# A change to a kernel

A Trainium2 kernel in raw Bass. Each change is traced through the code before it is run; then its result is given, and at the end why.

## The inputs

From the reference program:

~~~python
D_MODEL = 1024
BATCH = 1
SEQ = 256
DEPTH = 2
N_MIXERS = 2
HEAD_DIM = 64
N_HEADS = D_MODEL // HEAD_DIM
ATTN_WIDTH = N_HEADS * HEAD_DIM
ROPE_THETA = 10000.0
NORM_EPS = 1e-6
NSA_KV_HEADS = 2
NSA_GROUP = N_HEADS // NSA_KV_HEADS
NSA_KV_WIDTH = NSA_KV_HEADS * HEAD_DIM
NSA_BRANCHES = 3
CMP_LEN = 32
CMP_STRIDE = 16
CMP_HIDDEN = 256
SLC_LEN = 64
SLC_TOP = 16
WIN_LEN = 512
NSA_IN = ATTN_WIDTH + 6 * NSA_KV_WIDTH + ATTN_WIDTH + NSA_BRANCHES * N_HEADS
SLC_Q_BLOCK = 32
WIN_Q_BLOCK = 128
DIL_PATTERNS = ((128, 1), (512, 4), (2048, 16))
DIL_GROUP_HEADS = (N_HEADS - 2 * (N_HEADS // 3), N_HEADS // 3, N_HEADS // 3)
DIL_IN = 4 * ATTN_WIDTH
DIL_Q_BLOCK = 32
CHUNK = 64
Q_BLOCK = 128
NEG_INF = -1e30
LN_EPS = 1e-5
RMS_EPS = 1e-6
MLA_HEADS = 8
MLA_Q_RANK = 384
MLA_KV_RANK = 256
MLA_NOPE = 64
MLA_ROPE = 32
MLA_V = 64
SWA_HEADS = 8
SWA_KV_HEADS = 2
SWA_WINDOW = 128
SWA_LEFT_CHUNKS = SWA_WINDOW // CHUNK
FOX_HEADS = 8
CK_HEADS = 8
CK_LEFT_CHUNKS = 8
def setup_inputs(seed=0):
    out = dict(first_inputs(seed))
    for name, value in second_inputs(seed + 1).items():
        if name != "x":
            out[name + "_2"] = value
    return out
def setup_inputs(seed=0):
    import zlib
    import numpy as np
    out = dict(_drawn_inputs(seed))
    spreads = {}
    factors = {'norm_g': 4.83,
     'ada_b': 4.11,
     'nsa_pe_k': 8.0,
     'nsa_pe_v': 8.0,
     'nsa_ck_w1': 3.87,
     'nsa_ck_w2': 3.81,
     'ab_q_norm_2': 8.0,
     'ab_kv_norm_2': 8.0,
     'ab_sinks_2': 8.0,
     'cd_rel_bias_2': 7.991}
    for name, (base, spread) in spreads.items():
        noise = np.random.default_rng([zlib.crc32(name.encode()), seed]).standard_normal(out[name].shape)
        drawn = base * np.exp(spread * noise) if base else spread * noise
        out[name] = jnp.asarray(drawn.astype(out[name].dtype))
    for name, factor in factors.items():
        out[name] = (out[name] * factor).astype(out[name].dtype)
    return out
~~~

## The kernel

This version passes the check below. Parts that the changes do not touch are left out, as marked.

~~~python
from contextlib import ExitStack
import numpy as np
import concourse.bass as bass
from concourse import mybir
P = 128
D = 1024
T = 256
NT = T // P
KT = D // P
H = 16
DH = 64
HALF = DH // 2
SLOTS = 2
SLOT = 3072
ADA_W = 512
ADA_K = KT // 2
EARLY = (2, 0, 3, 1)
LATE_BLOCKS = ((0, 4), (0, 5), (1, 2), (1, 3), (1, 0), (1, 1), (1, 4), (1, 5))
LATE_NSA = 6
NSA_C, NSA_W = 8, 358
# ... lines 21 to 23 left out
OUT_C, OUT_W, OUT_K = 4, 512, KT // 2
LATE = len(LATE_BLOCKS)
# ... lines 26 to 58 left out
    def done(self, ins, sem=None):
# ... lines 60 to 69 left out
class Signals:
    def __init__(self, ctx, nc, stage, names):
        self.s = {n: ctx.enter_context(nc.semaphore(f"{stage}_{n}")) for n in names.split()}
# ... lines 73 to 79 left out
def two_stacks(nc, a, out):
    with ExitStack() as ctx:
        def sem(name):
            return ctx.enter_context(nc.semaphore(name))
        def stage(name, names):
            return Signals(ctx, nc, name, names)
        at_byte = [-(-nc.sbuf_base // 32) * 32]
        place = {}
        def sb(name, shape, dt=F32, over=None, skip=0):
            size = -(-4 * int(np.prod(shape[1:])) // 32) * 32
            if over is None:
                place[name] = at_byte[0]
                at_byte[0] += size
                assert at_byte[0] <= nc.sbuf_top, (name, at_byte[0], nc.sbuf_top)
            else:
                place[name] = place[over] + skip
            return nc.alloc_sbuf_tensor_at(name, list(shape), dt, offset=place[name])
# ... lines 97 to 99 left out
        hTh = sb("hTh", [P, KT, T], F32R)
        u = sb("u", [P, NT, 4 * D])
        qT = sb("qT", [P, 8, T])
        kT = sb("kT", [P, 8, T])
        q2T = sb("q2T", [P, 8, T])
        ring = sb("ring", [P, SLOTS, SLOT])
        whi = [sb("whi0", [P, SLOT], F32R), sb("whi1", [P, SLOT], F32R, over="qT")]
        wlo = [sb("wlo0", [P, SLOT], F32R), sb("wlo1", [P, SLOT], F32R, over="qT", skip=4 * SLOT)]
        scr = sb("scr", [P, 4, SW + 2])
        probT = sb("probT", [P, 4, SW])
        hTl = sb("hTl", [P, KT, T], F32R, over="scr")
        hidr = sb("hidr", [P, 2, 256], over="probT", skip=2048)
        sil = sb("sil", [P, 2, T], over="u")
        act = sb("act", [P, 2, T], over="u", skip=4 * 2 * T)
        acth = sb("acth", [P, 2, T], F32R, over="u", skip=8 * 2 * T)
        actl = sb("actl", [P, 2, T], F32R, over="u", skip=12 * 2 * T)
        hT2 = sb("hT2", [P, KT, 2, T], F32R, over="u", skip=16 * 2 * T)
        gsum = sb("gsum", [P, 2, T], over="u", skip=16 * 2 * T + 8 * KT * T)
        oTl = sb("oTl", [P, OUT_K, T], F32R, over="q2T", skip=4 * OUT_K * T)
        out_lo1 = sb("out_lo1", [P, OUT_K * OUT_W], F32R, over="rotk")
        out_hi3 = sb("out_hi3", [P, OUT_K * OUT_W], F32R, over="u")
        out_lo3 = sb("out_lo3", [P, OUT_K * OUT_W], F32R, over="u", skip=24576)
        tab = sb("tab", [P, TAB_W])
        mod0 = sb("mod0", [P, 3 * D])
        cTh = sb("cTh", [P, 5, T], F32R, over="mod0")
        cTl = sb("cTl", [P, 5, T], F32R, over="mod0", skip=4 * 5 * T)
# ... lines 126 to 140 left out
        ones = sb("ones", [P, P])
# ... lines 142 to 153 left out
        G = [ctx.enter_context(nc.psum_tensor(f"G{i}", [P, 512], F32)) for i in range(4)]
        S = [ctx.enter_context(nc.psum_tensor(f"S{i}", [P, 512], F32)) for i in range(2)]
        TB = [ctx.enter_context(nc.psum_tensor(f"T{i}", [P, 512], F32)) for i in range(2)]
        SB = [S, G[0:2]]
# ... lines 158 to 174 left out
        q_gain, kv_gain = small[:, 0:384], small[:, 384:640]
        sinks, forget = small[:, 640:648], small[:, 648:656]
        csil = small[:, 656:656 + KT]
# ... lines 178 to 183 stand in the diff
        sc_flat = kT[:, 4:6, :].rearrange("p a t -> p (a t)")[:, 0:NT * H * NCMP]
        sc = sc_flat.rearrange("p (h n) -> p h n", n=NCMP)
        pcT = kT[0:8 * NCMP, 6:8, :].rearrange("p a t -> p (a t)").rearrange("p (b c) -> p b c", b=4)
        flat = tmp[:].rearrange("p a b -> p (a b)")
        score_cols = kT[:, 6:8, :].rearrange("p a t -> p (a t)")
        landed = [sem(f"slot{i}_landed") for i in range(SLOTS)]
# ... lines 190 to 197 left out
        bias8_free = sem("bias8_free")
        dve_step, act_step, pool_step = sem("dve_step"), sem("act_step"), sem("pool_step")
# ... lines 200 to 206 stand in the diff
        out_ready, shared_ready, item_done = sem("out_ready"), sem("shared_ready"), sem("item_done")
        proj = {n: stage(n, "full taken") for n in ("nsa_in", "dil_in", "ab_in", "uq", "ukv", "cd_in")}
        outp = stage("outp", "full taken")
        ffn = [stage(f"ffn{i}", "gu_hi gu_lo dn_hi dn_lo gu_full gate_sum up_sum silu_done hidden high act_ready tiles alpha_set") for i in range(2)]
        att = stage("att", "scores maxes probs turns turned pv outs")
        nsa_s = stage("nsa", "pos_turned pos_taken cmp_copied cmp_sub cmp_summed kc_ready blocks hidden hidden_act hid_turned hid_taken hid8 kv_full kcT_ready vbd scored cmp_exp cmp_prob cmp_turned cmp_taken cmp_out cmp_added added rot_ready keys_ready gates_exp v_ready")
        dil_s = stage("dil", "rot_ready lse_in lse_out v_ready share gated")
        ab_s = stage("ab", "c_ready nope rot_ready v_ready squared sink_in sink_exp")
        cd_s = stage("cd", "f_in f_exp f_ln f_ready cum aug_ready v_ready")
# ... lines 216 to 224 left out
        for name, count in (("nsa_in", NSA_C), ("w1", 2), ("late", LATE_NSA + 2), ("nsa_out", OUT_C),
                            ("dil_in", 2 * DIL_C), ("late_gate", 2 * (LATE - LATE_NSA)), ("dil_out", OUT_C), ("ab_in", AB_C), ("uq", 1), ("ukv", 1),
# ... lines 227 to 229 left out
            if name not in ("w1", "late", "late_gate"):
# ... lines 231 to 235 left out
        late_item = [first["late"] + i for i in range(LATE_NSA + 2)] + [first["late_gate"] + i for i in range(2 * (LATE - LATE_NSA))]
        def shared_late(c):
            return 2 <= c < LATE_NSA
        def late_part(c, half):
            return 2 * c + half + 1 if c < 2 else c + 3 if c < LATE_NSA else LATE_NSA + 2 * (c - LATE_NSA) + half + 3
        near_raw = [sb("near0", [P, ADA_K, ADA_W], over="wlo0"), sb("near1", [P, ADA_K, ADA_W], over="hTh")]
        near = sb("near", [P, ADA_K, ADA_W], over="whi0")
        w1_early = [u[:, :, 1792:2816].rearrange("p t (k w) -> p t k w", k=4), tok[:].rearrange("p t (k w) -> p t k w", k=4)]
        w1_early_landed = [sem("w1_0_landed"), sem("w1_1_landed")]
        early_raw = [sb(f"early{i}", [P, ADA_K, ADA_W], over=o, skip=s)
                     for i, (o, s) in enumerate([("u", 8192 * q) for q in range(4)] * 2)]
        def out_high(item):
            half = OUT_K * OUT_W // 2
# ... lines 249 to 252 left out
        def out_low(item):
            half = OUT_K * OUT_W // 2
            part = (wlo[0], out_lo1, wlo[1], out_lo3)[item]
            return [part[:, 0:half], part[:, half:2 * half]]
        def out_tile(parts, k):
            return parts[k // 2][:, (k % 2) * OUT_W:(k % 2 + 1) * OUT_W]
        OUT_BANK = ((0, 1), (3, 2))
# ... lines 260 to 269 left out
        def wait_landed(eng, n, more=0):
            eng.wait_ge(landed[n % SLOTS], more * 16 + 16 * (n // SLOTS + 1))
# ... lines 272 to 279 left out
        NSA_OUT_LOW = LATE_NSA - 2 + OUT_QUARTERS - 1
        def split_done(name, item):
            return NSA_OUT_LOW + 2 * APART.index(name) + item + 1 + (1 if name == "cd_out" else 0)
# ... lines 283 to 288 left out
        def released(n):
            if n in late_item:
                return late["part"], late_item.index(n) + 1
# ... lines 292 to 302 left out
                return lo_done, part0[name] + m + 3
            if name in HALVED:
                return lo_done, part0[name] + 2 * m + 2
# ... lines 306 to 312 stand in the diff
            for half in range(half0, 2):
                n = late_item[late_part(c, half) - 1]
                wait_landed(pe, n)
                w = tiles_of(n, ADA_K, ADA_W)
# ... lines 317 to 333 stand in the diff
        SHARED = ("nsa_rot", "dil_rot", "ab_rot", "cd_rot")
        drawn0, drawn_n = {}, 0
        def plan_turn(name, groups, split=False):
            turns[name] = (groups, *turn_n, split)
            turn_n[0] += len(groups)
            turn_n[1] += sum(len(takes) for g, (_, takes) in enumerate(groups) if name not in SHARED or g % 2 == 0)
# ... lines 340 to 350 left out
        def turned_all(name):
            groups, _, t0, l0, split = turns[name]
            return (turn["low"], l0 + len(groups)) if split else (turn["taken"], t0 + sum(len(takes) for _, takes in groups))
# ... lines 354 to 356 left out
        def of_tile(groups, t):
            return [(g, group) for g, group in enumerate(groups) if t is None or g // TILE_GROUPS == t]
# ... lines 359 to 364 left out
        def turn_src(name, g, take):
            rows, cols, dst, n = take
            return turn_bank(name, g)[rows[0]:rows[1], cols[0]:cols[1]].rearrange("p (n c) -> p n c", n=n)[:, :, P - dst.shape[2]:]
        def turn_pe(pe, name, ready=None, tile=None, only=None):
            groups, _, t0, l0, split = turns[name]
            for g, (srcs, takes) in of_tile(groups, tile) if only is None else ((only, groups[only]),):
# ... lines 371 to 375 left out
                elif name not in SHARED and g >= 2 and turn_bank(name, g) is turn_bank(name, g - 2):
                    pe.wait_ge(*((turn["low"], l0 + g - 1) if split else (turn["taken"], t0 + (g - 1) * len(takes))))
                for n, (src, width) in enumerate(srcs):
                    ins = pe.transpose(turn_bank(name, g)[0:width, n * P:(n + 1) * P], src, ident)
                ins.then_inc(turn["turned"], 1)
        def turn_act(act_, name, tile=None, only=None):
            groups, g0 = turns[name][0:2]
            for g, (srcs, takes) in of_tile(groups, tile) if only is None else ((only, groups[only]),):
                if name in SHARED and g % 2 == 1:
                    continue
                act_.wait_ge(turn["turned"], g0 + g + 1)
                for take in takes:
                    act_.copy(take[2], turn_src(name, g, take)).then_inc(turn["taken"], 1)
# ... lines 389 to 394 left out
        def weave_turn(pe, name, k):
            if k >= 2:
                pe.wait_ge(woven["taken"], woven0[name] + k - 1)
            for b, (src, width) in enumerate(woven_groups[name][k][0]):
                ins = pe.transpose(G[3 - k % 2][0:width, b * P:(b + 1) * P], src, ident)
            ins.then_inc(woven["turned"], 1)
        def weave_draw(dve, name, k):
            dve.wait_ge(woven["turned"], woven0[name] + k + 1)
            rows, cols, dst, n = woven_groups[name][k][1][0]
            dve.tensor_copy(dst, G[3 - k % 2][rows[0]:rows[1], cols[0]:cols[1]].rearrange("p (n c) -> p n c", n=n)).then_inc(woven["taken"], 1)
        def turn_low(dve, name, tile=None, only=None):
            groups, _, t0, _, _ = turns[name]
            for g, (srcs, takes) in of_tile(groups, tile) if only is None else ((only, groups[only]),):
                dve.wait_ge(turn["taken"], t0 + g + 1)
                rows, cols, dst, n = takes[0]
# ... lines 410 to 443 left out
        def att_pe(pe, name, behind=None, after=None, bank_free=None):
# ... lines 445 to 460 left out
            for p in range(pairs + 2):
                if p < pairs:
# ... lines 463 to 467 left out
                    for q, k, bank in two:
                        pe.matmul(bank[:, P:SW], q[:, P:T], k[:, 0:T], start=True, stop=True).then_inc(att["scores"], 1)
# ... lines 470 to 487 left out
        def att_dve(dve, tl, name, bias_of, scale_of, take, sink=None, between=None, behind=None):
# ... lines 489 to 491 left out
            for p in range(n // 2 + 2):
                for i in (2 * p, 2 * p + 1):
                    if i < n:
# ... lines 495 to 497 left out
                        s, bank, bias, h = scr[:, i % 4, :], SB[p % 2][i % 2], bias_of(i), i % H
# ... lines 499 to 509 left out
                if sink is not None and 2 * p < n and sink(2 * p) is not None:
                    rows = slice(2 * p, 2 * p + 2)
                    dve.wait_ge(att["maxes"], 2 * (b0 + 2 * p + 2))
                    done(TT(den[:, rows, :], negmax[:, rows, :], over(sinks[:, 2 * p - 8:2 * p - 6], 2, NT), ALU.add), ab_s["sink_in"])
                if p >= 2:
                    dve.wait_ge(att["pv"], b0 + 2 * p - 2)
                    o, jobs_of = att_outs(name, p - 2), slice(2 * p - 4, 2 * p - 2)
                    rows = slice((2 * p - 4) % H, (2 * p - 4) % H + 2)
                    summed = o[:, :, :, DH:DH + 1]
                    if sink is not None and sink(2 * p - 4) is not None:
                        dve.wait_ge(ab_s["sink_exp"], p - 5)
                        summed = den[:, rows, :].unsqueeze(3)
# ... lines 522 to 525 left out
        def att_act(act_, name, sink=lambda i: False, between=None, behind=None):
            n, b0 = len(att_jobs[name]), att_base[name]
            def copies(p):
                for j in (2 * p - 2, 2 * p - 1):
                    act_.wait_ge(att["turns"], b0 + j + 1)
                    if j >= 4:
                        act_.wait_ge(att["pv"], b0 + j - 3)
                    act_.copy(probT[:, j % 4, :], TB[j % 2][:, 0:SW]).then_inc(att["turned"], 1)
            for p in range(n // 2 + 1):
                if p == n // 2 - 1:
                    copies(p)
                for i in (2 * p, 2 * p + 1):
                    if i < n:
                        act_.wait_ge(att["maxes"], 2 * (b0 + i) + 2)
                        h, s = i % H, scr[:, i % 4, :]
                        act_.activation(s[:, 1:1 + P], s[:, 1:1 + P], ACT.Exp, bias=negmax[:, h, 0:1], scale=-1.0).then_inc(att["probs"], 1)
# ... lines 542 to 545 left out
                if p >= 1:
                    if p != n // 2 - 1:
                        copies(p)
                    if sink(2 * p - 2):
                        rows = slice(2 * p - 2, 2 * p)
                        act_.wait_ge(ab_s["sink_in"], p - 4)
                        act_.activation(den[:, rows, :], den[:, rows, :], ACT.Exp).then_inc(ab_s["sink_exp"], 1)
# ... lines 553 to 610 left out
        def _(sp):
            def fetch(n, src, cols):
                if n >= SLOTS:
                    sp.wait_ge(*released(n - SLOTS))
                sp.dma_start(slot_of(n, cols), src).then_inc(landed[n % SLOTS], 16)
            def group(name, srcs, cols):
# ... lines 617 to 619 left out
                if count > 2 * SLOTS:
                    with sp.Fori(1, count // SLOTS) as i:
                        for j in range(SLOTS):
# ... lines 623 to 625 left out
                            sp.dma_start(slot_of(n0 + j, cols), srcs[i * SLOTS + j]).then_inc(landed[(n0 + j) % SLOTS], 16)
# ... lines 627 to 630 left out
            for b, block_of in enumerate(EARLY):
                if b >= 2:
                    sp.wait_ge(early["part"], b - 1)
# ... lines 634 to 641 left out
            for half in range(2):
                at = slice(half * NSA_HALF, (half + 1) * NSA_HALF)
                sp.dma_start(third_raw[:, at], a["nsa_w_in"][2][:, at]).then_inc(landed[0], 16)
            def fetch_w1(i):
                sp.dma_start(w1_early[i], a["cmp_w1"][i].rearrange("p (t k w) -> p t k w", t=2, k=4)).then_inc(w1_early_landed[i], 16)
            for n in range(2, NSA_C):
                if n > 2:
                    fetch(n, a["nsa_w_in"][n], KT * NSA_W)
                if n == 2:
                    sp.wait_ge(early["full"], len(EARLY))
# ... lines 652 to 700 left out
        def _(pool):
            pool.memset(cb[:], 0.0).then_inc(consts_set, 1)
            pool.memset(mhalf[:], -0.5).then_inc(consts_set, 1)
            pool.memset(ones[:], 1.0).then_inc(consts_set, 1)
# ... lines 705 to 769 left out
            def high_quarter(quarter):
                n, w = first["nsa_out"], OUT_K * OUT_W // 4
                if quarter == 0:
                    pool.wait_ge(landed[n % 2], 16 * (n // 2 + 1))
# ... lines 774 to 785 left out
            def split_item(name):
                pool.wait_ge(used, split0[name] - 1)
                for item in range(2):
                    n = first[name] + item
                    pool.wait_ge(landed[n % 2], 16 * (n // 2 + 1))
# ... lines 791 to 854 left out
        def _(pe):
# ... lines 856 to 859 left out
            def gemm_chunk(name, st, m, j, w, n_k=KT, between=None):
                pe.wait_ge(lo_done, m * (2 if name in HALVED else 1) + (part0[name] + 1))
                wh, wl = (part[j % 2][:, 0:n_k * w].rearrange("p (k w) -> p k w", k=n_k) for part in (whi, wlo))
                for t in range(NT):
# ... lines 864 to 870 left out
                    ins.then_inc(st["full"] if t == 0 else used, 1)
# ... lines 872 to 875 left out
            def gemm(name, st, count, w, before, turn_name, ready, banks_free=None, between=None, behind=None):
# ... lines 877 to 894 left out
                chunk_part(0, 0, range(KT)).then_inc(st["full"], 1)
# ... lines 896 to 901 left out
                chunk_part(1, 0, range(turn_after, KT)).then_inc(st["full"], 1)
# ... lines 903 to 918 left out
            def wide(name, st, k0, k_n, w, free):
# ... lines 920 to 922 left out
                for t in range(NT):
                    for half in range(2):
# ... lines 925 to 929 left out
                        ins.then_inc(st["full"] if (t, half) != (1, 1) else used, 1)
# ... lines 931 to 989 left out
            def project_out(i, name, half_ready, all_ready, next_turn, next_ready, early=True):
                l0 = turns[f"o{i}"][3]
                def item(n, t, low_):
                    half, late_half = n // 2, n % 2
                    bank = G[OUT_BANK[half][t]]
# ... lines 995 to 1018 left out
                item(1, 0, 3).then_inc(outp["full"], 1)
                item(2, 0, 3)
                item(3, 0, 3).then_inc(outp["full"], 1)
                item(1, 1, 4).then_inc(outp["full"], 1)
# ... lines 1023 to 1025 left out
                item(3, 1, 4).then_inc(outp["full"], 1)
# ... lines 1027 to 1041 left out
            for b in range(len(EARLY)):
                bank = S[b % 2]
# ... lines 1044 to 1048 left out
                ins.then_inc(early["part"], 1)
# ... lines 1050 to 1055 left out
                pe.wait_ge(early["summed"], b + 1)
                at = EARLY[b] * ADA_W
                pe.matmul(early_bank[b][:], ones[:], mod0[:, at:at + ADA_W], start=True, stop=True).then_inc(early["full"], 1)
# ... lines 1059 to 1067 left out
                if b % 2 == 1:
                    for t in range(NT):
                        pe.wait_ge(early["taken"], 2 * (b // 2) + t + 1)
# ... lines 1071 to 1075 left out
            for m in range(NSA_C):
                if m >= 2:
                    pe.wait_ge(st["taken"], 2 * (m - 1))
                if m < 2:
                    first_products(m, 0, 1).then_inc(st["full"], 1)
# ... lines 1081 to 1131 left out
            def compressed_scores():
                pe.wait_ge(nsa_s["kcT_ready"], 4)
                pe.wait_ge(nsa_s["vbd"], 2)
                for pr in range(H // 2):
                    g, j = pr // 4, pr % 4
                    ins = pe.matmul(G[3][32 * j:32 * j + 32, g * T:(g + 1) * T], kc2[:, g, :], q2T[:, pr, :], start=True, stop=True)
                ins.then_inc(nsa_s["scored"], 1)
            def compressed_scores_turn():
                pe.wait_ge(nsa_s["cmp_copied"], 1)
                for t in range(NT):
                    for g in range(2):
                        at = (2 * t + g) * P
                        ins = pe.transpose(G[3][:, at:at + P], score_cols[:, g * T + t * P:g * T + (t + 1) * P], ident)
# ... lines 1145 to 1156 left out
            def nsa_behind(p):
                if p == 0:
                    wait_turned(pe, "nsa_rot")
                    compressed_kv()
# ... lines 1161 to 1170 stand in the diff
                    if p == 2:
                        pe.wait_ge(nsa_s["cmp_sub"], 1)
# ... lines 1173 to 1191 stand in the diff
                wh, wl = (part[j][:, 0:DIL_K * DIL_W].rearrange("p (k w) -> p k w", k=DIL_K) for part in (whi, wlo))
                for k in range(DIL_K):
                    if t == 0 and k % 2 == 0:
                        pe.wait_ge(lo_done, m * 2 + (part0["dil_in"] + 1 + k // 2))
                    kk, ts = j * DIL_K + k, slice(t * P, (t + 1) * P)
                    ins = split_products(G[2 * block + t][:], hTh[:, kk, ts], hTl[:, kk, ts], wh[:, k, :], wl[:, k, :],
# ... lines 1198 to 1204 left out
            dil_item(1, 1, 0, 0).then_inc(st["full"], 1)
# ... lines 1206 to 1210 left out
            def dil_block(b, block):
                pe.wait_ge(st["taken"], b * 2 - 2)
                for j in range(2):
                    for t in range(NT):
# ... lines 1215 to 1217 left out
                        elif j == 1:
                            ins.then_inc(st["full"], 1)
# ... lines 1220 to 1227 left out
                turn_pe(pe, "dil_rot", rotated, only=g)
            pe.wait_ge(proj["dil_in"]["taken"], 2 * DIL_C)
# ... lines 1230 to 1240 stand in the diff
                if p == 2:
# ... lines 1242 to 1255 stand in the diff
            project_out(1, "dil_out", (out_ready, 3), (out_ready, 4), "x0", norm_tiles(2), early=False)
            def latents_turn():
# ... lines 1258 to 1299 left out
            def decay_behind(m):
                if m == CD_C - 1:
# ... lines 1302 to 1304 left out
                    pe.matmul(S[0][:, 8:16], ones[:], f[:, 0:8], start=False, stop=True).then_inc(cd_s["cum"], 1)
# ... lines 1306 to 1322 left out
        def _(sc_e):
# ... lines 1324 to 1329 left out
            def high(name, q, j, cols, halves=(0, 1)):
                n0, k0 = first[name], split0[name]
                n = n0 + j
                sc_e.wait_ge(landed[n % 2], q * 16 + 16 * (n // 2 + 1))
                early = name in ("dil_in", "ab_in") and isinstance(q, int) and (q, j) == (0, 0)
                if not early and (not isinstance(q, int) or k0 + 2 * q + j >= 2):
                    sc_e.wait_ge(used, q * 2 + (k0 + j - 1))
                raw = third_raw if name == "nsa_in" and (q, j) == (1, 0) else ring[:, n % 2, 0:cols]
                if name in HALVED:
                    for half in halves:
                        if early:
                            sc_e.wait_ge(used, k0 - (1 if (name, half) == ("ab_in", 1) else 2))
                        at = slice(half * cols // 2, (half + 1) * cols // 2)
                        sc_e.copy(whi[(k0 + j) % 2][:, at], raw[:, at]).then_inc(hi_done, 1)
                else:
                    sc_e.copy(whi[(k0 + j) % 2][:, 0:cols], raw).then_inc(hi_done, 1)
            def high_out(name, item, halves=(0, 1)):
                n = first[name] + item
                sc_e.wait_ge(landed[n % 2], 16 * (n // 2 + 1))
                raw, parts = ring[:, n % 2, 0:OUT_K * OUT_W], out_high(item)
                if item in (1, 3):
                    for half in halves:
                        at = half * OUT_K * OUT_W // 2
                        ins = sc_e.copy(parts[half], raw[:, at:at + OUT_K * OUT_W // 2])
                        if item == 3 or half == 1:
                            ins.then_inc(hi_done, 1)
                else:
                    sc_e.copy(whi[1][:, 0:OUT_K * OUT_W], raw).then_inc(hi_done, 1)
            def take_chunk(name, st, q, j, w, silu=False):
                at = q * (2 * w) + j * w
                for t in range(NT):
                    if t == 0:
                        sc_e.wait_ge(st["full"], q * 2 + j + 1)
# ... lines 1363 to 1367 left out
                    else:
                        sc_e.copy(dst, bank_of(name, j, t)[:, 0:w]).then_inc(st["taken"], 1)
# ... lines 1370 to 1413 left out
            def early_high(j, half):
                n, at = first["cd_in"] + j, slice(half * KT * CD_W // 2, (half + 1) * KT * CD_W // 2)
                sc_e.wait_ge(landed[n % 2], 16 * (n // 2 + 1))
# ... lines 1417 to 1420 left out
                sc_e.copy(whi[j][:, at], ring[:, n % 2, at]).then_inc(hi_done, 1)
# ... lines 1422 to 1438 left out
            def take_wide(name, st, at, w, behind=None):
                for t in range(NT):
                    for half in range(2):
                        n = 2 * t + half
                        if n < 3:
                            sc_e.wait_ge(st["full"], n + 1)
                        else:
                            sc_e.wait_ge(used, split0[name] + 1)
                        sc_e.copy(u[:, t, at + half * w:at + (half + 1) * w], G[n][:, 0:w]).then_inc(st["taken"], 1)
                    if behind is not None:
                        behind(t)
            def ffn_act(name, turn_name, st):
                n0, k0 = first[name], split0[name]
                gu, dn = slice(0, 2 * KT * P), slice(2 * KT * P, 3 * KT * P)
                def high_gu(q, b, peeled=False):
                    sc_e.wait_ge(landed[b], q * 16 + 16 * (n0 // 2 + 1))
# ... lines 1455 to 1458 left out
                    sc_e.copy(whi[b][:, gu], ring[:, b, gu]).then_inc(st["gu_hi"], 1)
                def high_dn(q, b):
                    sc_e.wait_ge(used, q * 2 + (k0 + b - 1))
                    sc_e.copy(whi[b][:, dn], ring[:, b, dn]).then_inc(st["dn_hi"], 1)
# ... lines 1463 to 1465 left out
                def high_act(q, b):
                    sc_e.wait_ge(st["hidden"], q * 2 + b + 1)
                    sc_e.copy(acth[:, b, :], act[:, b, :]).then_inc(st["high"], 1)
# ... lines 1469 to 1493 left out
            def nsa_take(m):
# ... lines 1495 to 1498 left out
                for t in range(NT):
                    if t == 0:
                        sc_e.wait_ge(proj["nsa_in"]["full"], m + 1)
                    else:
                        sc_e.wait_ge(used, split0["nsa_in"] + m + 1)
                    bank, lo, hi = G[(m % 2) * 2 + t], max(z_lo, 0), min(z_hi, NSA_W)
                    if lo > 0:
                        sc_e.copy(u[:, t, at:at + lo], bank[:, 0:lo])
                    if hi < NSA_W:
                        sc_e.copy(u[:, t, at + hi:at + NSA_W], bank[:, hi:NSA_W])
                    sc_e.activation(u[:, t, at + lo:at + hi], bank[:, lo:hi], ACT.Silu).then_inc(proj["nsa_in"]["taken"], 1)
            def hidden_act(v):
                sc_e.wait_ge(nsa_s["hidden"], 2 * v + 2)
                sc_e.copy(hidr[:, v, :], S[v][:, 0:256]).then_inc(nsa_s["hidden_act"], 1)
            def first_high(c, half):
                if half == 0:
                    sc_e.wait_ge(w1_early_landed[c], 16)
                else:
                    sc_e.wait_ge(*((w1_early_landed[0], 32), (landed[1], 16))[c])
                at = slice(half * NSA_HALF, (half + 1) * NSA_HALF)
                sc_e.copy(whi[c][:, at], ring[:, c, at]).then_inc(hi_done, 1)
# ... lines 1520 to 1540 left out
            sc_e.copy(peT[:], TB[0][:, 0:32].rearrange("p (v c) -> p v c", v=2)).then_inc(nsa_s["pos_taken"], 1)
# ... lines 1542 to 1560 left out
            def late_copies(p):
                if p == 2:
                    sc_e.wait_ge(nsa_s["cmp_sub"], 1)
                    sc_e.activation(sc[:], sc[:], ACT.Exp).then_inc(nsa_s["cmp_exp"], 1)
# ... lines 1565 to 1572 stand in the diff
                    turn_act(sc_e, "o0", only=0)
                    turn_act(sc_e, "o0", only=1)
                    high_out("nsa_out", 1, (1,))
            def near_scale(c, k):
                if k == 0:
                    sc_e.wait_ge(near_landed[c % 2], 16 * (c // 2))
                    if c > 2:
                        sc_e.wait_ge(item_done, c - 2)
                sc_e.activation(near[:, k, :], near_raw[c % 2][:, k, :], ACT.Copy, scale=cb[:, k, 0:1]).then_inc(near_scaled, 1)
            def near_quarters(i):
                for c in range(2, LATE_NSA):
                    if 0 <= i - 2 * LATE_AT[c] + 4 < ADA_K:
# ... lines 1585 to 1590 stand in the diff
            def dil_high(b, j):
                high("dil_in", b, j, DIL_K * DIL_W)
            def dil_take(b, t, block, silu):
                if t == 0:
                    sc_e.wait_ge(proj["dil_in"]["full"], b + 1)
# ... lines 1596 to 1600 left out
                else:
                    sc_e.copy(dst, G[2 * block + t][:]).then_inc(proj["dil_in"]["taken"], 1)
# ... lines 1603 to 1619 left out
                    dil_high(b, j)
                    dil_take(b - 1, j, (b - 1) % 2, b - 1 >= z_from)
            for t in range(NT):
# ... lines 1623 to 1633 stand in the diff
            att_act(sc_e, "dil", between=lse_weights, behind=dil_copies)
            sc_e.wait_ge(dil_s["share"], 1)
            for g in range(3):
                cols = slice(offs[g] * DH, offs[g + 1] * DH)
                if g == 2:
                    turn_act(sc_e, "o1", only=0)
                    turn_act(sc_e, "o1", only=1)
                    sc_e.wait_ge(dil_s["gated"], 1)
                ins = sc_e.activation(tok[:, 1, cols], tok[:, 1, cols], ACT.Copy, scale=share[:, 1, g:g + 1])
                if g > 0:
                    ins.then_inc(shared_ready, 1)
            project_out(1, "dil_out", "dil")
            def latent_squares():
                sc_e.wait_ge(proj["ab_in"]["taken"], 4)
                for i, (lo, w) in enumerate(((0, 384), (384, 256))):
# ... lines 1649 to 1658 left out
            for t in range(NT):
                sc_e.copy(qcat[:, t, :].rearrange("p (h d) -> p h d", h=8)[:, :, 0:DH],
                         u[:, t, 1536:2304].rearrange("p (h d) -> p h d", h=8)[:, :, 0:DH]).then_inc(ab_s["nope"], 1)
            def keys_nope(t):
                sc_e.wait_ge(proj["ukv"]["taken"], 2 * t + 2)
                sc_e.copy(kcat[:, t, :].rearrange("p (h d) -> p h d", h=8)[:, :, 0:DH],
# ... lines 1665 to 1690 left out
        def _(dve):
# ... lines 1692 to 1707 left out
            def moments(src, t, pieces, layer_norm, eps):
                for c, piece in enumerate(src):
# ... lines 1710 to 1729 left out
            def ada_norm(i, mod, t):
# ... lines 1731 to 1736 left out
                for half, sig in enumerate((norm["half"], norm["ready"])):
# ... lines 1738 to 1763 left out
            def low_out(name, item):
# ... lines 1765 to 1767 left out
                if item == 3:
                    for half in range(2):
                        at = half * OUT_K * OUT_W // 2
                        dve.wait_ge(hi_done, part + half)
                        TT(lo[half], raw[:, at:at + OUT_K * OUT_W // 2], hi[half].bitcast(F32), ALU.subtract).then_inc(lo_done, 1)
                else:
                    dve.wait_ge(hi_done, part)
                    TT(wlo[1][:, 0:OUT_K * OUT_W], raw, whi[1][:, 0:OUT_K * OUT_W].bitcast(F32), ALU.subtract).then_inc(lo_done, 1)
            def project_out(i, name, gatev, between, finish, turn_name, ahead=None):
# ... lines 1777 to 1784 left out
                def evict(n, t, half):
                    dve.wait_ge(outp["full"], 4 * i + n + 1)
# ... lines 1787 to 1905 left out
            def early_sum(b, meanwhile=None):
                dve.wait_ge(early["part"], b + 1)
                part = mod0[:, EARLY[b] * ADA_W:(EARLY[b] + 1) * ADA_W]
                TT(part, part, S[b % 2][:], ALU.add).then_inc(early["summed"], 1)
                if meanwhile is not None:
                    meanwhile()
                dve.wait_ge(early["full"], b + 1)
# ... lines 1913 to 1990 left out
            def compressed_kv():
                dve.wait_ge(nsa_s["kv_full"], 1)
                for g in range(2):
                    for odd in range(2):
                        rows = slice(odd * DH, (odd + 1) * DH)
                        done(dve.tensor_copy(kc2[rows, g, odd * NCMP:(odd + 1) * NCMP], G[3][rows, g * NCMP:(g + 1) * NCMP]), nsa_s["kcT_ready"])
# ... lines 1997 to 1999 left out
            def compressed_max():
# ... lines 2001 to 2004 left out
                for t in range(NT):
                    part = slice(t * H * NCMP, (t + 1) * H * NCMP)
                    turned = G[3][:, t * T:(t + 1) * T].rearrange("p (r w) -> p r w", r=H // 2)[:, :, 0:2 * NCMP]
# ... lines 2008 to 2026 left out
            def take_gated(p, o, summed, r):
                branch, q = 1 + p // (H // 2), p % (H // 2)
                done(dve.reciprocal(r.unsqueeze(3), summed))
# ... lines 2030 to 2040 left out
            def late_steps(i):
                if i % 2 == 1 and i // 2 in LATE_AT:
                    late_sum(dve, LATE_AT.index(i // 2), G[3])
                if i in (27, 29, 31):
                    low_quarter((i - 27) // 2)
            def low_quarter(quarter):
                n, w = first["nsa_out"], OUT_K * OUT_W // OUT_QUARTERS
                dve.wait_ge(*((hi_done, part0["nsa_out"] + 1) if quarter == 3 else (item_done, LATE_NSA - 2 + quarter + 1)))
# ... lines 2049 to 2052 left out
            def woven(p):
                if p == 0:
                    compressed_kv()
                elif p == 1:
                    compressed_max()
                elif p == 3:
                    compressed_prob()
                elif p in OUT_AT:
                    compressed_out(OUT_AT.index(p))
                elif p == 15:
# ... lines 2063 to 2066 left out
                elif p == H:
# ... lines 2068 to 2077 left out
            gate_heads(12, 16, out_ready)
            dve.wait_ge(hi_done, part0["nsa_out"] + 2)
            for half in range(2):
# ... lines 2081 to 2087 stand in the diff
                ada_norm(1, mod1, t)
            def behind_turns(low_of):
                def between(half):
# ... lines 2091 to 2099 left out
            group = [g for g, n in enumerate(group_heads) for _ in range(n)]
            late_sum(dve, LATE_NSA, G[3])
# ... lines 2102 to 2104 left out
            def group_weights(i):
                if i % 2 == 1 and i // 2 in LATE_DIL:
                    late_sum(dve, LATE_NSA + LATE_DIL.index(i // 2), G[3])
# ... lines 2108 to 2111 left out
            def dil_steps(p):
# ... lines 2113 to 2115 left out
                elif p == 7:
# ... lines 2117 to 2124 left out
            def weight_pair(p, summed):
                pair_ = by_pair[:, 2 * p:2 * p + 2, :]
                done(TT(pair_.unsqueeze(3), pair_.unsqueeze(3), summed, ALU.mult))
# ... lines 2128 to 2136 left out
            def take_shared(p, o, summed, r):
                if p >= H // 2 - 2:
                    weight_pair(p, summed)
# ... lines 2140 to 2143 left out
                set_gated(p, o, summed, r, dil_s["gated"] if p == H // 2 - 1 else None)
            dve.wait_ge(proj["dil_in"]["taken"], 2 * DIL_C)
            attention("dil", lambda i: table(f"dil{group[i]}"), take_shared, between=group_weights,
                      behind=dil_steps)
# ... lines 2148 to 2154 stand in the diff
                    low("ab_in", 0, 1, KT * AB_W, (1,))
                squared_var(1, t)
                dve.wait_ge(norm["rstd"], 2 * 2 + t + 1)
                for half, sig in enumerate((norm["half"], norm["ready"])):
# ... lines 2159 to 2170 left out
            for i, (lo, w, gain) in enumerate(latents):
# ... lines 2172 to 2336 left out
~~~

## The check

Each version is built for the chip and then run in the instruction-level simulator with its race detector on. The run must end, and the outputs must be finite and agree with the reference within bounds. A version can fail by a data race, a semaphore race, a deadlock, NaN or inf, wrong values, a read of memory that it has not written, or a refusal by the build. The simulator fills memory that was never written with NaN and refuses most reads of bytes that still belong to an earlier tile.

## Change 1, to the kernel above

~~~diff
--- before.py
+++ after.py
@@ -178,6 +178,7 @@
         mod1 = bias8
         third_raw = bias8[:, 0:KT * NSA_W]
         squares = glse[:, 7, 0:4]
+        late_rows = sb("late_rows", [P, 2, ADA_W], over="hTh", skip=4 * KT // 2 * T)
         a2 = u[:, 0, 2864:2864 + 4 * T].rearrange("p (v g t) -> p v g t", v=2, g=2)
         blkT = u[:, 1, 2864:2864 + 1024].rearrange("p (v c w) -> p v c w", v=2, c=16)
         vbd = rotk[0:8 * NCMP, :, 512:1024]
@@ -200,7 +201,7 @@
         early_landed = [sem(f"early{m}_landed") for m in range(4)]
         near_landed, near_scaled = [sem("near0_landed"), sem("near1_landed")], sem("near_scaled")
         gains_loaded = sem("gains_loaded")
-        early, late = stage("ada_early", "part summed full taken"), stage("ada_late", "part summed full taken")
+        early, late = stage("ada_early", "part summed full taken"), stage("ada_late", "part summed full taken landed")
         norm = stage("norm", "var rstd ready half resid squared meaned mean centered")
         turn = stage("turn", "turned taken low drawn")
         woven = stage("woven", "turned taken")
@@ -306,7 +307,7 @@
             return lo_done, part0[name] + m + 1
         def branch_out(q):
             return tmp[:, 1, (q % 2) * 256:(q % 2 + 1) * 256].rearrange("p (j t d) -> p j t d", j=2, t=NT)
-        OUT_AT, LATE_AT, LATE_DIL = (6, 8, 10, 12), (2, 4, 7, 9, 11, 13), (-1, 2)
+        OUT_AT, LATE_AT, FULL_AT, LATE_DIL = (6, 8, 10, 12), (2, 4, 7, 9, 11, 13), (9, 13), (-1, 2)
         late_dst = [(mod0 if stack == 0 else mod1)[:, b * ADA_W:(b + 1) * ADA_W] for stack, b in LATE_BLOCKS]
         def late_parts(pe, c, bank):
             half0 = 1 if shared_late(c) else 0
@@ -317,17 +318,26 @@
                 for k in range(ADA_K):
                     ins = pe.matmul(bank[32 * k:32 * k + 32, :], cb[:, half * ADA_K + k, :], w[:, k, :], start=(half == half0), stop=(half == 1))
                 ins.then_inc(late["part"], 1)
-        def late_full(pe, c, bank):
-            pe.wait_ge(late["summed"], c + 1)
-            pe.matmul(bank[:], ones[:], late_dst[c], start=True, stop=True).then_inc(late["full"], 1)
+        LATE_GROUPS = (range(0, 4), range(4, LATE_NSA), range(LATE_NSA, LATE))
+        def late_full(pe, n, bank):
+            for j, c in enumerate(LATE_GROUPS[n]):
+                pe.wait_ge(late["summed"], c + 1)
+                ins = pe.matmul(bank[32 * j:32 * j + 32, :], ones[:, 0:32], late_dst[c], start=True, stop=True)
+            ins.then_inc(late["full"], 1)
         def late_sum(dve, c, bank):
             dve.wait_ge(late["part"], late_part(c, 1))
             if shared_late(c):
                 dve.wait_ge(item_done, c - 1)
             dve.tensor_tensor(late_dst[c], late_dst[c], bank[:], ALU.add).then_inc(late["summed"], 1)
-        def late_take(act_, c, bank):
-            act_.wait_ge(late["full"], c + 1)
-            act_.copy(late_dst[c], bank[:]).then_inc(late["taken"], 1)
+        def late_take(act_, n, bank):
+            rows = 32 * len(LATE_GROUPS[n])
+            act_.wait_ge(late["full"], n + 1)
+            act_.copy(late_rows[0:rows, n % 2, :], bank[0:rows, :]).then_inc(late["taken"], 1)
+        def late_spread(act_, n, k):
+            j, i = k // 4, k % 4
+            if k == 0:
+                act_.wait_ge(late["taken"], n + 1)
+            act_.dma_start(late_dst[LATE_GROUPS[n][j]][32 * i:32 * i + 32, :], late_rows[32 * j:32 * j + 32, n % 2, :]).then_inc(late["landed"], 16)
         TILE_GROUPS = D // P // 4
         turns = {}
         turn_n = [0, 0, 0]
@@ -1161,10 +1171,11 @@
                 elif p == 1:
                     compressed_scores()
                 elif p == 5:
-                    pe.wait_ge(late["taken"], 2)
+                    pe.wait_ge(late["summed"], 2)
                     compressed_turn()
                 elif p in OUT_AT:
-                    pe.wait_ge(late["taken"], sum(at < p for at in LATE_AT))
+                    pe.wait_ge(late["summed"], sum(at < p for at in LATE_AT))
+                    pe.wait_ge(late["taken"], sum(at < p for at in FULL_AT))
                     compressed_out(OUT_AT.index(p))
                 elif p in LATE_AT:
                     c = LATE_AT.index(p)
@@ -1173,19 +1184,19 @@
                     else:
                         if p > OUT_AT[0]:
                             pe.wait_ge(nsa_s["cmp_summed"], sum(at < p for at in OUT_AT))
-                        pe.wait_ge(late["taken"], c)
+                        pe.wait_ge(late["summed"], c)
                     late_parts(pe, c, G[3])
                 elif p == H:
                     turn_half(0, 0, out_ready, 1)
             def nsa_after(p):
                 if p == 1:
                     compressed_scores_turn()
-                if p in LATE_AT:
-                    late_full(pe, LATE_AT.index(p), G[3])
+                if p in FULL_AT:
+                    late_full(pe, FULL_AT.index(p), G[3])
             pe.wait_ge(mod1_loaded, 16)
             pe.wait_ge(nsa_s["v_ready"], NT + 1)
             def late_all_taken():
-                pe.wait_ge(late["taken"], LATE_NSA)
+                pe.wait_ge(late["taken"], 2)
             att_pe(pe, "nsa", nsa_behind, nsa_after, late_all_taken)
             project_out(0, "nsa_out", (out_ready, 1), (out_ready, 2), "h1", norm_tiles(1))
             def dil_item(m, j, t, block):
@@ -1230,11 +1241,10 @@
             late_parts(pe, LATE_NSA, G[3])
             for g in range(2, 4):
                 turn_pe(pe, "dil_rot", rotated, only=g)
-            late_full(pe, LATE_NSA, G[3])
             wait_turned(pe, "dil_rot")
             def dil_behind(p):
                 if p == 0:
-                    pe.wait_ge(late["taken"], LATE_NSA + 1)
+                    pe.wait_ge(late["summed"], LATE_NSA + 1)
                 if p < 2:
                     weave_turn(pe, "dil", 2 * p)
                     weave_turn(pe, "dil", 2 * p + 1)
@@ -1242,14 +1252,14 @@
                     pe.wait_ge(woven["taken"], woven0["dil"] + 4)
                 if p in LATE_DIL:
                     c = LATE_NSA + LATE_DIL.index(p)
-                    pe.wait_ge(late["taken"], c)
+                    pe.wait_ge(late["summed"], c)
                     late_parts(pe, c, G[3])
             def dil_after(p):
-                if p in LATE_DIL:
-                    late_full(pe, LATE_NSA + LATE_DIL.index(p), G[3])
+                if p == LATE_DIL[1]:
+                    late_full(pe, 2, G[3])
             pe.wait_ge(dil_s["v_ready"], NT + 1)
             def gate_taken():
-                pe.wait_ge(late["taken"], LATE)
+                pe.wait_ge(late["taken"], 3)
             att_pe(pe, "dil", dil_behind, dil_after, gate_taken)
             keep_busy(2, G[1])
             pe.wait_ge(shared_ready, 1)
@@ -1565,8 +1575,8 @@
                 if p == 5:
                     sc_e.wait_ge(nsa_s["cmp_turned"], 1)
                     sc_e.copy(pcT[:], G[3][0:8 * NCMP, :].rearrange("p (b c) -> p b c", b=4)).then_inc(nsa_s["cmp_taken"], 1)
-                if p in LATE_AT:
-                    late_take(sc_e, LATE_AT.index(p), G[3])
+                if p in FULL_AT:
+                    late_take(sc_e, FULL_AT.index(p), G[3])
                 if p == H:
                     sc_e.wait_ge(hi_done, part0["nsa_out"] + 1)
                     high_out("nsa_out", 1, (0,))
@@ -1585,6 +1595,11 @@
                         near_scale(c, i - 2 * LATE_AT[c] + 4)
             def item_quarters(i):
                 near_quarters(i)
+                for k in (2 * i - 40, 2 * i - 39):
+                    if 0 <= k < 16:
+                        late_spread(sc_e, 0, k)
+                    elif 16 <= k < 24:
+                        late_spread(sc_e, 1, k - 16)
             sc_e.wait_ge(used, split0["nsa_in"] + NSA_C)
             att_act(sc_e, "nsa", between=item_quarters, behind=late_copies)
             project_out(0, "nsa_out", "nsa")
@@ -1623,11 +1638,13 @@
                 dil_take(DIL_C - 1, t, (DIL_C - 1) % 2, True)
             sc_e.activation(gate[:, 0, 0:1], gate[:, 0, 0:1], ACT.Exp)
             turn_act(sc_e, "dil_rot")
-            late_take(sc_e, LATE_NSA, G[3])
             def dil_copies(p):
-                if p in LATE_DIL:
-                    late_take(sc_e, LATE_NSA + LATE_DIL.index(p), G[3])
+                if p == LATE_DIL[1]:
+                    late_take(sc_e, 2, G[3])
             def lse_weights(i):
+                for k in (2 * i - 12, 2 * i - 11):
+                    if 0 <= k < 8:
+                        late_spread(sc_e, 2, k)
                 if i == H - 1:
                     sc_e.wait_ge(dil_s["lse_in"], 1)
                     sc_e.activation(lse[:, 0, :], lse[:, 0, :], ACT.Exp).then_inc(dil_s["lse_out"], 1)
@@ -2081,7 +2098,7 @@
                 at = slice(half * OUT_K * OUT_W // 2, (half + 1) * OUT_K * OUT_W // 2)
                 ins = TT(out_low(1)[half], ring[:, (first["nsa_out"] + 1) % SLOTS, at], out_high(1)[half].bitcast(F32), ALU.subtract)
             ins.then_inc(lo_done, 1)
-            dve.wait_ge(late["taken"], LATE_NSA)
+            dve.wait_ge(late["landed"], 64 * LATE_NSA)
             def norm_1(t):
                 if t == 1:
                     low("dil_in", 0, 1, DIL_K * DIL_W, (1,))
@@ -2148,7 +2165,7 @@
             turn_low(dve, "o1", only=0)
             share_group(2)
             turn_low(dve, "o1", only=1)
-            dve.wait_ge(late["taken"], LATE)
+            dve.wait_ge(late["landed"], 64 * LATE)
             g_final = next_vec()
             def norm_2(t):
                 if t == 1:
~~~

### Trace

1. The hunks, in order.
- `late_rows`: `[P, 2, 512]` F32, over `hTh`, skip `4 * KT // 2 * T`.
- Stage `ada_late` gains the semaphore `landed`.
- `FULL_AT = (9, 13)` is added.
- `late_full` now handles groups 0..3, 4..5 and 6..7, with 32-row outputs in one bank. `late_take` copies a bank into `late_rows`. `late_spread` issues DMAs from the scalar queue into `late_dst`.
- PE "nsa": waits on `late["taken"]` become waits on `summed`, plus `taken` by group.
- PE "dil": the same, with one full at `LATE_DIL[1]`.
- ACT "nsa": takes happen at p = 9 and 13, and spreads are issued from `item_quarters`.
- ACT "dil": one take at p = 2, and spreads are issued from `lse_weights`.
- DVE: waits on `late["landed"]` for `64 * LATE_NSA` and `64 * LATE`.

2. Counts of the spreads. In "nsa", `k in (2 * i - 40, 2 * i - 39)` starts at i = 20 with k = 0, 1. At i = 24 it gives 8, 9, and at i = 27 it gives 14, 15, which ends group 0. At i = 28..31 it gives 16..23, which is group 1 with k = 0..7. That is 24 DMAs × 16 = 384 = 64 × 6. In "dil", `2 * i - 12` gives k = 0..7 at i = 6..9, so 8 more DMAs bring 512 = 64 × 8. Both DVE waits ask for the full total of every DMA issued so far, so sharing one semaphore lets no partial count pass. The counts agree.

3. Could a wait on `taken` block for ever? Group 0 is taken at p = 9 (i = 18, 19), ahead of its spread at i = 20. Group 1 is taken at p = 13 (i = 26, 27), ahead of i = 28. Group 2 is taken at p = 2 (i = 4, 5), ahead of i = 6. `late_full(pe, 0)` needs `summed` ≥ 4. The items c = 0..3 are at p = 2, 4, 7, 9, so c = 3 is issued by PE in `nsa_behind(9)`, before `nsa_after(9)`. Group 1 needs c = 5 at p = 13, also in place. PE at p = 10 asks `taken` ≥ 1, p = 12 asks 1, and `late_all_taken` asks 2. No cycle shows in the printed lines.

4. Operands of the grouped matmul. `ones[:, 0:32]` gives 32 output partitions starting at 0, 32, 64 or 96, with N = 512, which is one bank. The Trainium skill's PSUM page has `first_mm` clear bits for the bank × the quadrants written only, so each `start=True` touches its own quadrant. The product sums over 128 partitions, and all 32 rows hold the same sum. ACT reads rows 0..127 for group 0 and 0..63 for groups 1 and 2, all of them written. This place holds.

5. Bank G[3]. DVE's `late_sum` reads G[3] and increments `summed`, and PE waits for it before the next `late_parts` and before `late_full`. After `late_full` at p = 9, PE's next use of G[3] is at p = 10, behind `taken` ≥ 1. Reuse after p = 13 stands behind `late_all_taken`. The bank is ordered.

6. `late_dst` being overwritten by the spread: PE's read of it finished before `full`, ACT waited for `full`, and the DMA waits for `taken`. Chunks i = 0..3 of each block cover partitions 0..127. Ordered.

7. Bytes of `late_rows`. `hTh` is 8 × 256 × 4 = 8192 bytes per partition. The skip is 4 * 8 // 2 * 256 = 4096, so `late_rows[:, 0, :]` holds bytes 4096..6143 of `hTh` and `late_rows[:, 1, :]` holds 6144..8191. No overrun. Who else owns these bytes during the NSA attention? `near_raw` has `sb("near1", [P, ADA_K, ADA_W], over="hTh")`: 4 × 512 × 4 = 8192 bytes, all of it. So `late_rows[:, 0, :]` is exactly `near1[:, 2, :]`, and `late_rows[:, 1, :]` is `near1[:, 3, :]`, on all partitions.

8. Are the lifetimes apart? `near_scale(c, k)` runs at i − 2·LATE_AT[c] + 4 = k. For c = 2 that is i = 10..13. For c = 3 (near1) it is i = 14..17, for c = 4 it is 18..21, and for c = 5 (near1 again) it is 22..25. For c = 5 it waits `near_landed[1]` ≥ 32 at i = 22 and reads `near1[:, 2, :]` at i = 24. So the second load of near1 must follow the c = 3 reads at i ≤ 17 and land by i = 22. `late_take(sc_e, 0, G[3])` writes the same bytes at p = 9, about i = 18, 19, and the group 0 spreads read them from i = 20 through 27.

9. Does anything order that load with the take? The printed ACT stream has no wait on the second landing before i = 22, and the take waits only for `late["full"]` ≥ 1. That rests on `summed` ≥ 4, i.e. items c = 0..3, whose near1 contents are the first load. The SP lines that issue the second load are left out, but the diff does not alter them, so they carry no wait on the new `landed` semaphore. If the load is issued once c = 3 is scaled, its write and ACT's take are unordered writes to the same bytes. Were it held until after the take, it would still be unordered with the spread DMAs that read `late_rows` from i = 20. Were it complete before the take, `near_scale(5, 2)` at i = 24 would meet bytes of `late_rows` in place of weights.

10. The remaining half: `late_rows[:, 1, :]` is written at p = 13, after `near_scale(5, 3)` at i = 25, and the take waits for `late["full"]` ≥ 2, which rests on item 5's sum and so on its wait for `item_done`, so it is clear of c = 5. In "dil", `late_rows[:, 0, :]` is written at p = 2, after PE's wait for `proj["dil_in"]["taken"]` at 2 × DIL_C, so the projection's reads of `hTh` are over. Whether `keep_busy` reads `hTh` is in lines left out. Neither adds an earlier fault.

11. Weighing. The overlap of `late_rows[:, 0, :]` with the c = 5 load of `near1` is certain, since both are live between i = 20 and i = 24. A refused read or wrong values would follow on any timing. The race detector should meet it first, as the near1 DMA write against ACT's copy into `late_rows`, or against the spread's reads. The forecast is a data race, with a refused read as the fallback if hidden waits happen to order the load.

Verdict before the run: it fails with a data race (chance of passing: 4 in 100).

### Result

The version failed with a data race.

~~~text
PsumBankConflict: PSUM bank conflict (core 0): DVE READ(G3) and the earlier PE WRITE(G3) both use PSUM bank 3, partitions 0-31, and nothing orders them: the earlier instruction is PE instruction #729 and engine DVE is only synchronized with PE instructions through #722.
Prior Instruction I-1592 :  PE Matmult wait:S[ada_late_summed]>=1 out=[dt.float32@G3_set:[[512, 32], [1, 512]]] in=[dt.float32@mod0_77_set+2048:[[3072, 128], [1, 512]], dt.float32@ones_95_set:[[128, 128], [1, 32]]] start_tensor_calc=True stop_tensor_calc=True tile_size=(128, 32) tile_position=(0, 0) 
Current Instruction I-6457 : DVE TensorTensor wait:S[item_done]>=2 out=[dt.float32@bias8_80_set+1536:[[3072, 128], [1, 512]]] in=[dt.float32@bias8_80_set+1536:[[3072, 128], [1, 512]], dt.float32@G3_set:[[512, 128], [1, 512]]] op=AluOpType.add  update:S[ada_late_summed]++1
~~~

## Trying a fix

The PE write is `late_full(pe, 0, G[3])` at j = 0: `summed` >= 1, input `mod0` + 2048. The DVE read is `late_sum` for c = 3: `item_done` >= 2 is c - 1, output `bias8` + 1536 is block 3. At p = 9, `late_parts` leaves item 3 in `G[3]`; then the added loop starts with a count met long before, so its first matmul may overwrite rows 0-31 unread. Step 5 assumed the wait covered all items. Groups 1 and 2 repeat the slip. PE must await the group's last sum before its first matmul. Steps 7 to 9 name a second fault: `late_rows` over `near1`. Columns 0 to 1023 of `mod0` hold early blocks, likely dead after the first norm, and `cTh` likely comes only after "dil"; a fresh allocation might exceed `nc.sbuf_top`.

~~~diff
--- before.py
+++ after.py
@@ -179,5 +179,5 @@
         third_raw = bias8[:, 0:KT * NSA_W]
         squares = glse[:, 7, 0:4]
-        late_rows = sb("late_rows", [P, 2, ADA_W], over="hTh", skip=4 * KT // 2 * T)
+        late_rows = sb("late_rows", [P, 2, ADA_W], over="mod0")
         a2 = u[:, 0, 2864:2864 + 4 * T].rearrange("p (v g t) -> p v g t", v=2, g=2)
         blkT = u[:, 1, 2864:2864 + 1024].rearrange("p (v c w) -> p v c w", v=2, c=16)
@@ -321,6 +321,6 @@
         LATE_GROUPS = (range(0, 4), range(4, LATE_NSA), range(LATE_NSA, LATE))
         def late_full(pe, n, bank):
+            pe.wait_ge(late["summed"], LATE_GROUPS[n][-1] + 1)
             for j, c in enumerate(LATE_GROUPS[n]):
-                pe.wait_ge(late["summed"], c + 1)
                 ins = pe.matmul(bank[32 * j:32 * j + 32, :], ones[:, 0:32], late_dst[c], start=True, stop=True)
             ins.then_inc(late["full"], 1)
~~~

The waits become 4, 6 and 8, each reached by a `late_sum` that needs only parts already issued, so every read of `G[3]` precedes the group's first write without a cycle. The staging rows take 4096 bytes at the start of `mod0`, clear of gate blocks 4 and 5 at byte 8192, and leave `near1` whole. The main risk is a left-out user of those bytes during the two attentions; a further unordered access around the new DMAs is also possible. Chance of passing: 72 in 100.

The patched version passed the check.

The run confirms the group-wide wait and found no fault in either hunk; nothing was run on a chip. The wait cures the bank race and gives up only the overlap of a group's first matmuls with its last sum. It serves all three groups. "every read of `G[3]`" holds only for the sums up to the group's last: `late_take` reads the bank after the group's writes. "needs only parts already issued" is too narrow: for items 2 to 5 `late_sum` also waits for `item_done`, which is raised in lines left out. The patch adds no cycle even so, because the last matmul of each group already waited for the same count. That the start of `mod0` is idle during the two attentions was a guess, since the lines that would show it are left out. The `near1` hunk was not tested alone.

## Why change 1 failed

The deciding rule is in the Trainium skill's PSUM page: two engines on one bank and quadrant need an order. By that page a chip is harmed too. An overlap raises `PSUM_COLLISION` and gives wrong reads, and an early write would also destroy item 3's parts. Before the change, each item's full product waited for that same item's sum, which had read the bank.

The trace in hindsight. The outcome, a data race, was reached by a wrong cause: the reported pair is on the bank that the trace cleared.

Step 5 is false where it says that PE waits for the sum before `late_full`; the wait before the next `late_parts` is there, but the first matmul of `late_full` asks for 1, not 4. Its close, "The bank is ordered", falls with it.

Step 11 is false where it says the detector "should meet it first, as the near1 DMA write"; it stopped on bank 3.

The `late_rows` overlap in steps 7 and 8 recounts correctly: the skip of 4096 gives `near1[:, 2, :]`, read at i = 24, while spreads are issued from i = 20 to 27. It is likely a second real fault, but no run showed it. The patched version lacks it, because the rows now lie over `mod0`. Steps 9 and 10 leaned partly on left-out lines.

To carry over. When single-item PSUM writes are batched into one loop over a reused bank, check the first write's wait against the last reader of that bank, and not only against the readiness of its own operand.
